# A change to a kernel

A Trainium2 kernel in raw Bass. Each change is traced through the code before it is run; then its result is given, and at the end why.

## The inputs

From the reference program:

~~~python
D_MODEL = 1024
BATCH = 1
SEQ = 256
DEPTH = 1
EPS = 1e-6
CONV_WIDTH = 4
N_BRANCHES = 3
GMLP_WIDTH = D_MODEL
GMLP_GROUPS = 8
GMLP_GROUP_DIM = GMLP_WIDTH // GMLP_GROUPS
GMLP_CHUNK = 128
LRU_WIDTH = D_MODEL
LRU_HEADS = 8
LRU_HEAD_DIM = LRU_WIDTH // LRU_HEADS
LRU_C = 8.0
SSD_WIDTH = D_MODEL
SSD_HEAD_DIM = 64
SSD_HEADS = SSD_WIDTH // SSD_HEAD_DIM
SSD_GROUPS = 4
SSD_HEADS_PER_GROUP = SSD_HEADS // SSD_GROUPS
SSD_STATE = 128
SSD_CHUNK = 128
SSD_CONV_DIM = SSD_WIDTH + 2 * SSD_GROUPS * SSD_STATE
MLP_HIDDEN = 4 * D_MODEL
GMLP_IN = 2 * GMLP_WIDTH
LRU_IN = 2 * LRU_WIDTH
SSD_IN = SSD_WIDTH + SSD_CONV_DIM + SSD_HEADS
GATE_IN = N_BRANCHES * D_MODEL
D_IN = GMLP_IN + LRU_IN + SSD_IN + GATE_IN
SPLIT_POINTS = (GMLP_IN,
                GMLP_IN + LRU_IN,
                GMLP_IN + LRU_IN + SSD_WIDTH,
                GMLP_IN + LRU_IN + SSD_WIDTH + SSD_CONV_DIM,
                GMLP_IN + LRU_IN + SSD_IN)
HEAD_DIM = 64
ATT_HEADS = 8
D_FF = 2816
def setup_inputs(seed=0):
    out = dict(first_inputs(seed))
    for name, value in second_inputs(seed + 1).items():
        if name != "x":
            out[name + "_2"] = value
    return out
def setup_inputs(seed=0):
    import zlib
    import numpy as np
    out = dict(_drawn_inputs(seed))
    spreads = {}
    factors = {'lru_b_r': 8.0,
     'lru_b_i': 6.653,
     'rwkv_w2_2': 2.798,
     'rwkv_k_k_2': 2.768,
     'rwkv_lnx_w_2': 3.679,
     'rwkv_lnx_b_2': 22.2,
     'ffn2_post_g_2': 3.543,
     'attn_out_g_2': 2.824,
     'rwkv_r_k_2': 2.892}
    for name, (base, spread) in spreads.items():
        noise = np.random.default_rng([zlib.crc32(name.encode()), seed]).standard_normal(out[name].shape)
        drawn = base * np.exp(spread * noise) if base else spread * noise
        out[name] = __import__('jax').numpy.asarray(drawn.astype(out[name].dtype))
    for name, factor in factors.items():
        out[name] = (out[name] * factor).astype(out[name].dtype)
    return out
~~~

## The kernel

This version passes the check below. Parts that the changes do not touch are left out, as marked.

~~~python
from contextlib import ExitStack
import numpy as np
import concourse.bass as bass
from concourse import mybir
F32 = mybir.dt.float32
F32R = mybir.dt.float32r
ALU = mybir.AluOpType
ACT = mybir.ActivationFunctionType
AX_X = mybir.AxisListType.X
P = 128
T = 256
D = 1024
# ... lines 13 to 15 left out
RING = 4
# ... lines 17 to 23 left out
HD = 64
AB = 4
RC = 64
NRC = T // RC
# ... lines 28 to 45 left out
        self.name, self.dram, self.first, self.n = name, dram, first, n
# ... lines 47 to 55 left out
    def seg(name, dram, first, n, operand, kt=KB):
# ... lines 57 to 100 left out
def tiles(eng, n, peel=False):
    first = 1 if peel else 0
    for i in range(first * RING):
        yield i, i % RING, i // RING
    groups = n // RING - first
    if groups > 1:
        with eng.Fori(first, first + groups) as q:
            for j in range(RING):
                yield q * RING + j, j, q
        done = n // RING * RING
    else:
        done = first * RING
    for i in range(done, n):
        yield i, i % RING, i // RING
# ... lines 115 to 119 left out
    def do(self, ins):
        ins.then_inc(self.sem, 1)
        self.n += 1
    def settle(self, back=0):
        self.eng.wait_ge(self.sem, self.n - back)
SMALL_EVENTS = (
    "x_in consts_in lru_w_in step_v step_a sq rms_mm rms_sqrt hi_ready lo_ready tiles_used evacuated "
    "act_out op_ready zeroed ssd_silu conv_done rs_col_mm dt_mm rs_ready sp_z sp_exp sp_ln sp_u adt acs_mm acs "
    "ds_exp xs_tr xs_ev b_tr b_ev cb_mm cbm xdec st_mm st_ev rb_mm e_min e_exp ex_exp mt ce y_mm y_ev "
    "yz gn_sq gn_mm gn_sqrt gn_done "
    "v_sum_mm v_cent v_sq v_var_mm v_sqrt v_scaled v_norm v_tr v_ev gws mix_mm mix_ev "
    "merged lru_conv ri_mm ri_sig lru_at lru_q lru_sqrt lru_done ssd_done "
    "hid_t hid_w "
    "x_final "
# ... lines 134 to 140 stand in the diff
    k = Kit()
    k.nc = nc
    def sb(name, shape, dtype=F32):
        return ctx.enter_context(nc.sbuf_tensor(name, shape, dtype))
    k.raw = sb("raw_ring", [P, RING, TILE])
    k.whi = sb("weight_hi", [P, RING, TILE], F32R)
    k.wlo = sb("weight_lo", [P, RING, TILE], F32R)
# ... lines 148 to 150 left out
    k.ident = sb("ident", [P, P])
    k.tri = sb("tri", [P, P])
    k.blk = sb("block_ones", [P, P])
# ... lines 154 to 164 left out
    k.arena = sb("arena", [P, arena_floats + 6 * KB * T])
# ... lines 166 to 171 left out
    k.slots = [ctx.enter_context(nc.psum_tensor(f"product{i}", [P, 512], F32)) for i in range(RING)]
    k.bank = [ctx.enter_context(nc.psum_tensor(f"bank{i}", [P, 512], F32)) for i in range(4)]
    k.half_bank = [k.bank, k.slots]
    k.landed = [ctx.enter_context(nc.semaphore(f"landed{i}")) for i in range(RING)]
    k.s = {name: ctx.enter_context(nc.semaphore(name)) for name in SMALL_EVENTS}
    k.segs = {g.name: g for g in plan()}
    k.total = sum(g.n for g in k.segs.values())
# ... lines 179 to 183 left out
    for name, _, buf in OPERANDS:
# ... lines 185 to 190 left out
    def region(start, blocks, width=T):
        return k.arena[:, start:start + blocks * width].rearrange("p (b t) -> p b t", b=blocks)
# ... lines 193 to 231 left out
    k.stack = sb("stacked_identity", [P, RC])
    k.us = region(0, 15)
# ... lines 234 to 237 left out
    k.kk = region(6144, 4)
    k.reset = k.arena[:, 20000:21024]
    k.bv = region(1024, 4)
    k.y_att = region(10784, 4)
    k.ia = region(11808, 8)
    k.lc = region(13856, 8)
    k.lx = region(15904, 8)
    k.en = region(17952, 8)
    k.kd = region(20000, 8)
    tail = arena_floats
    k.cbaq = k.arena[:, tail + 4096:tail + 12288].rearrange("p (w d b t) -> p w d b t", w=4, d=2, b=AB)
    k.att_v = region(tail, NCH, 512)
    k.att_s = region(tail + 1024, 2, 512)
# ... lines 251 to 266 stand in the diff
def col(k, name, b=0):
    c = COLS[name] + b
    return k.cols[:, c:c + 1]
class Small:
    def __init__(self, k):
# ... lines 272 to 292 left out
def sync_program(k, sp, a, out):
    for seg in k.segs.values():
        w = seg.kt * P
        for i, j, _ in tiles(sp, seg.n, peel=seg.start == 0):
            slot = (seg.start + j) % RING
            if seg.start or not isinstance(i, int) or i >= RING:
                sp.wait_ge(k.s["lo_ready"], i + (seg.start - RING + 1))
            src = a[seg.dram][at(sp, i + seg.first), :, :].rearrange("o p n -> p (o n)")
            sp.dma_start(k.raw[:, slot, 0:w], src).then_inc(k.landed[slot], 16)
    sp.wait_ge(k.s["out_done"], 1)
# ... lines 303 to 312 stand in the diff
    mm = k.nc.tensor.matmul
    for i, j, _ in tiles(pe, seg.n, peel=seg.start == 0):
        slot = (seg.start + j) % RING
        pe.wait_ge(k.s["lo_ready"], i + (seg.start + 1))
        if seg.start or not isinstance(i, int) or i >= RING:
            pe.wait_ge(k.s["evacuated"], i + (seg.start - RING + 1))
        w_hi, w_lo, ps = k.whi[:, slot, :], k.wlo[:, slot, :], k.slots[slot][:, 0:T]
# ... lines 320 to 327 left out
def column_sums(k, src, blocks, bank, weights=None):
    for b in range(blocks):
        last = k.nc.tensor.matmul(bank, (weights or k.ones)[:], src[:, b, :], start=b == 0, stop=b == blocks - 1)
    return last
def tensor_program(k, pe):
    s, mm, c = k.s, k.nc.tensor.matmul, Small(k)
    pe.wait_ge(s["consts_in"], 16 * CONST_DMAS)
    norms = [0]
    def rms_sums(src):
        norms[0] += 1
        pe.wait_ge(s["sq"], 2 * norms[0])
        column_sums(k, src, KB, k.bank[0][:, 0:T]).then_inc(s["rms_mm"], 1)
# ... lines 340 to 343 left out
        last = mm(k.bank[1][:, ch:ch + 1], k.rs[:, ch * P:(ch + 1) * P], k.ident[:, 0:1], start=True, stop=True)
    last.then_inc(s["rs_col_mm"], 1)
    op = k.made["hn"]
    for ch in range(NCH):
        tok = slice(ch * P, (ch + 1) * P)
# ... lines 349 to 358 left out
    mm(k.bank[1][:, 32:64], k.ones[:], c.adt, start=True, stop=True).then_inc(s["acs_mm"], 1)
# ... lines 360 to 370 left out
        last = k.nc.tensor.transpose(k.bank[2][:, g * P:(g + 1) * P], k.xc[:, 8 + g, 0:P], k.ident[:])
    last.then_inc(s["b_tr"], 1)
    for ch in range(NCH):
# ... lines 374 to 377 left out
        for g in range(GROUPS):
            tok = slice(ch * P, (ch + 1) * P)
# ... lines 380 to 449 left out
    for b in range(KB):
# ... lines 451 to 453 left out
        mm(k.bank[2 + b % 2][:, T:512], k.wi[:, b, :], k.xb[:, b, :], start=True, stop=True).then_inc(s["ri_mm"], 1)
# ... lines 455 to 460 left out
    for c1 in range(UP_CHUNKS):
# ... lines 462 to 468 left out
        for c1 in range(len(FF2_CHUNKS)):
# ... lines 470 to 477 left out
    def lora(which, src, banks, half=None):
        rows = slice(0, P) if half is None else slice(64 * half, 64 * half + 64)
# ... lines 480 to 486 left out
    lora(0, k.us[:, 12, :], k.bank[2:4], 1).then_inc(s["w_mm"], 1)
# ... lines 488 to 490 left out
    lora(1, k.us[:, 13, :], k.bank[2:4], 1).then_inc(s["a_mm"], 1)
    pe.wait_ge(s["rope_in"], 48)
    pe.wait_ge(s["evacuated"], k.segs["qkv"].start + 12)
    for b in range(8):
        last = mm(k.slots[b // 2][:, (b % 2) * T:(b % 2 + 1) * T], k.pre[:, 2, 0:P], k.qkv[:, b, :],
                  start=True, stop=True)
# ... lines 497 to 500 left out
    lora(2, k.us[:, 14, :], k.bank[0:2]).then_inc(s["g_mm"], 1)
    s4 = k.slots
    def by_head(out, lhs, rhs, start=True, stop=True):
        for rows in (slice(0, HD), slice(HD, P)):
            last = mm(out[rows], lhs[rows], rhs[rows], start=start, stop=stop)
        return last
# ... lines 507 to 523 left out
    for h in range(ATT_HEADS):
# ... lines 525 to 540 left out
        if h == 1:
            pe.wait_ge(s["kk_sq"], 1)
            for b in range(AB):
                last = mm(k.slots[b // 2][:, (b % 2) * T:(b % 2 + 1) * T], k.blk[:], k.en[:, b, :],
                          start=True, stop=True)
            last.then_inc(s["kk_mm"], 1)
        if h == 4:
            pe.wait_ge(s["kk_sqrt"], 1)
            pe.wait_ge(s["lw_scan"], 1)
            for c in range(NRC):
                for b in range(AB):
# ... lines 552 to 558 stand in the diff
            last = k.nc.tensor.transpose(k.slots[b // 2][:, (b % 2) * T + ch * P:(b % 2) * T + (ch + 1) * P],
                                         k.att_o[:, ch, b * P:(b + 1) * P], k.ident[:])
# ... lines 561 to 656 stand in the diff
        pe.wait_ge(s["y_norm"], n + 1)
        for b in range(AB):
            for c in chunks:
                last = by_head(s4[b // 2][:, (b % 2) * T + c * RC:(b % 2) * T + (c + 1) * RC], k.ytok[:, c, b, :],
                               k.stack[:])
    last.then_inc(s["y_fm"], 1)
    dense(k, pe, "out_2")
    rms_sums(k.sq)
    ffn("ffn2")
def vector_evacuate(k, v, name, write, first=0, last=None):
    seg = k.segs[name]
    last = seg.n if last is None else last
    for i, j, q in tiles(v, last - first):
        slot = (seg.start + first + j) % RING
        v.wait_ge(k.s["tiles_used"], i + (seg.start + first + 1))
        write(i + first, i + (seg.start + first), j, q, k.slots[slot][:, 0:T])
def vector_to_scalar(k, v, name, first=0, last=None):
    base = k.act_before[name]
    def write(i, t, j, q, product):
        if base or not isinstance(i, int) or i >= RING:
            v.wait_ge(k.s["act_out"], i + (base - RING + 1))
# ... lines 678 to 680 left out
def make_operand(k, v, steps, name, first, src, scalar=None):
    op = k.made[name]
    if op.free:
        v.wait_ge(k.s["tiles_used"], op.free)
    n = len(src)
    for b in range(n + 1):
        if b < n:
            hi = op.hi[:, first + b, :]
            if scalar is None:
                steps.do(k.nc.vector.tensor_copy(hi, src[b]))
            else:
                steps.do(k.nc.vector.tensor_scalar(hi, src[b], scalar(b), None, ALU.mult))
        if b > 0:
            steps.settle(1 if b < n else 0)
            hi, lo = op.hi[:, first + b - 1, :].bitcast(F32), op.lo[:, first + b - 1, :]
            if scalar is None:
                ins = k.nc.vector.tensor_tensor(lo, src[b - 1], hi, ALU.subtract)
            else:
                ins = k.nc.vector.scalar_tensor_tensor(lo, src[b - 1], scalar(b - 1), hi, ALU.mult, ALU.subtract)
            ins.then_inc(k.s["op_ready"], 1)
def vector_rms(k, v, steps, sem, value, dst=None):
# ... lines 702 to 704 left out
def conv(k, v, steps, src, dst, blocks, w, bias, n_blocks):
    for tap in range(4):
        for b in blocks:
            x, wt = src[:, b, tap:tap + T], col(k, w, tap * n_blocks + b)
# ... lines 709 to 713 left out
def gated_sum(k, v, gate, first=False):
    def write(i, t, j, q, product):
# ... lines 716 to 719 left out
        if not first:
            v.wait_ge(k.s["evacuated"], t + 1)
            k.nc.vector.tensor_tensor(m, m, g, ALU.add).then_inc(k.s["merged"], 1)
    return write
def vector_program(k, v):
    s, c, nv = k.s, Small(k), k.nc.vector
    st = Steps(v, s["step_v"])
# ... lines 727 to 815 left out
    nv.tensor_tensor(k.xdec.rearrange("p (h q) -> p h q", h=16), k.xdt[:, 0, :].rearrange("p (h q) -> p h q", h=16),
                     c.ds.unsqueeze(2).to_broadcast([P, 16, 64]), ALU.mult).then_inc(s["xdec"], 1)
    for ch in range(NCH):
        v.wait_ge(s["cb_mm"], ch + 1)
        nv.tensor_tensor(k.cbm[:, ch * 4:ch * 4 + 4, :], k.bank[3 - ch][:].rearrange("p (g t) -> p g t", g=4),
                         k.tri[:].unsqueeze(1).to_broadcast([P, 4, P]), ALU.mult).then_inc(s["cbm"], 1)
# ... lines 822 to 831 left out
    def y_out(b):
        v.wait_ge(s["y_mm"], 2 * b + 2)
        nv.scalar_tensor_tensor(k.xc[:, b, :], k.xc[:, b, :], col(k, "ssd_d", b), k.bank[2 + b % 2][:, 0:T],
                                ALU.mult, ALU.add).then_inc(s["y_ev"], 1)
# ... lines 836 to 870 left out
    for half in range(2):
        h4 = slice(4 * half, 4 * half + 4)
        nv.tensor_tensor(k.v[:, h4, :], k.v[:, h4, :], k.rv[:].unsqueeze(1).to_broadcast([P, 4, T]),
                         ALU.subtract).then_inc(s["v_cent"], 1)
# ... lines 875 to 883 left out
    nv.tensor_tensor(k.gws, k.gws, k.tri[:].unsqueeze(1).to_broadcast([P, 8, P]), ALU.mult).then_inc(s["gws"], 1)
    for n in range(4):
        v.wait_ge(s["mix_mm"], n + 1)
        two = slice(2 * n, 2 * n + 2)
        nv.tensor_tensor(k.gmix[:].rearrange("p (g c t) -> p g c t", g=2, c=NCH),
                         k.bank[n % 2][:].rearrange("p (g c t) -> p g c t", g=2, c=NCH),
                         k.bs[:, two, :].unsqueeze(2).to_broadcast([P, 2, NCH, P]), ALU.add).then_inc(s["mix_ev"], 1)
# ... lines 891 to 900 left out
    def lru(half):
        h4 = slice(4 * half, 4 * half + 4)
# ... lines 903 to 926 left out
    def add_to(dst, first=False):
# ... lines 928 to 935 left out
    def accumulate(name, dst, first=False):
        if not first:
            v.wait_ge(s["evacuated"], k.segs[name].start)
        vector_evacuate(k, v, name, add_to(dst, first))
        v.wait_ge(s["evacuated"], k.segs[name].start + 8)
# ... lines 941 to 948 left out
    def split_hidden(op, block, base, e):
# ... lines 950 to 954 left out
        nv.tensor_tensor(lo, hid, hi.bitcast(F32), ALU.subtract).then_inc(s["op_ready"], 1)
# ... lines 956 to 973 left out
    def scaled(dst, src, name, factor=None):
# ... lines 975 to 1016 left out
    sm = k.small
# ... lines 1018 to 1026 left out
    def plain(dst, offset=0):
# ... lines 1028 to 1032 left out
    v.wait_ge(s["evacuated"], k.segs["rwkv_in"].start + 15)
# ... lines 1034 to 1052 left out
    def kk_squares():
# ... lines 1054 to 1056 left out
        nv.tensor_tensor(k.en[:, 0:4, :], k.kk[:], k.kk[:], ALU.mult).then_inc(s["kk_sq"], 1)
# ... lines 1058 to 1065 left out
    def decay_before():
        st.settle()
        nv.tensor_tensor(wide(k.lx), wide(k.lc), wide(k.lw), ALU.subtract).then_inc(s["lw_scan"], 1)
# ... lines 1069 to 1076 left out
    def kk_norm(half):
        v.wait_ge(s["kk_sqrt"], 1)
        root = wide(k.en[:, 4 + 2 * half:6 + 2 * half, :])
        st.do(nv.tensor_scalar(root, root, 1e-12, None, ALU.max))
        st.settle()
        st.do(nv.reciprocal(wide(k.en[:, 2 * half:2 * half + 2, :]), root))
    def kk_and_a():
        st.settle()
        st.do(nv.tensor_tensor(k.kk[:], k.kk[:], k.en[:, 0:4, :], ALU.mult))
        st.settle()
        v.sem_inc(s["l_ex"], 1)
# ... lines 1088 to 1093 stand in the diff
        elif h == 1:
            decay_scans()
        elif h == 2:
            decay_before()
# ... lines 1098 to 1107 stand in the diff
    for n in range(4):
        two = k.qkv[:, 2 * n:2 * n + 2, :]
        st.do(nv.tensor_tensor(two, two, bc(k.pre[:, 0, :], 2), ALU.mult))
        o = k.att_s[:, n % 2, :].rearrange("p (b t) -> p b t", b=2)
        st.do(nv.tensor_tensor(o, k.slots[n][:].rearrange("p (b t) -> p b t", b=2), bc(k.pre[:, 1, :], 2), ALU.mult))
        st.settle()
        nv.tensor_tensor(two, two, o, ALU.add).then_inc(s["rope_ev"], 1)
    v.wait_ge(s["att_in"], 16)
    def attention_probabilities(h):
# ... lines 1117 to 1120 left out
        nv.scalar_tensor_tensor(sc, k.slots[2 + h % 2][:], HD ** -0.5, wide(k.att_mask), ALU.mult,
                                ALU.add).then_inc(s["s_ev"], 1)
# ... lines 1123 to 1139 left out
    st.do(nv.reciprocal(sm[:, 112:128], sm[:, 96:112]))
    st.settle()
    den = sm[:, 112:128].rearrange("p (h i) -> p i h", i=2)
    for it in range(NCH):
        o = k.att_o[:, it, :].rearrange("p (h q) -> p h q", h=8)
        st.do(nv.tensor_tensor(o, k.bank[it][:].rearrange("p (h q) -> p h q", h=8),
                               den[:, it, :].unsqueeze(2).to_broadcast([P, 8, 64]), ALU.mult))
    st.settle()
    sq = k.att_p.rearrange("p a b -> p (a b)")
    st.do(nv.tensor_tensor(sq, k.att_o.rearrange("p a b -> p (a b)"), k.att_o.rearrange("p a b -> p (a b)"), ALU.mult))
# ... lines 1150 to 1155 stand in the diff
    v.wait_ge(s["o_sqrt"], 1)
    st.do(nv.reciprocal(sm[:, 160:176], sm[:, 144:160]))
    st.settle()
    o = k.att_o.rearrange("p a (h q) -> p (a h) q", h=8)
    nv.tensor_tensor(o, o, sm[:, 160:176].unsqueeze(2).to_broadcast([P, 16, 64]), ALU.mult).then_inc(s["o_fin"], 1)
    v.wait_ge(s["ex_exp2"], 1)
    v.wait_ge(s["p_exp"], 1)
    v.wait_ge(s["g_mm"], 1)
    for d in range(2):
# ... lines 1165 to 1180 stand in the diff
    over4 = lambda x: x.unsqueeze(1).to_broadcast([P, 4, RC])
    stack4 = over4(k.stack[:])
    BEFORE, BEFORE_OR_SAME = 6, 7
# ... lines 1184 to 1214 stand in the diff
                                for c1 in range(256 + 32 * n, 288 + 32 * n, 8))
        wide4 = lambda x: x.unsqueeze(3).to_broadcast([P, 2, AB, RC])
        st.do(nv.tensor_reduce(mean, y, AX_X, ALU.add))
        st.settle()
        st.do(nv.tensor_scalar(mean, mean, 1.0 / HD, None, ALU.mult))
        st.settle()
        st.do(nv.tensor_tensor(y, y, wide4(mean), ALU.subtract))
        st.settle()
        st.do(nv.tensor_tensor(k.ysq, y, y, ALU.mult))
        st.settle()
        nv.tensor_reduce(var, k.ysq, AX_X, ALU.add).then_inc(s["y_sq"], 1)
        v.wait_ge(s["y_sqrt"], n + 1)
# ... lines 1227 to 1251 stand in the diff
                    v.wait_ge(s["t_ev"], 10 * j + 2 * level + h - 1)
                    nv.tensor_tensor(k.tc[:, h4(h), :], bank64(h, 1), k.tc[:, h4(h), :],
# ... lines 1254 to 1269 stand in the diff
            v.wait_ge(s["sa_mm"], 2 * j + h + 1)
            nv.tensor_copy(k.sa[:, h4(h), :], bank64(h, 0)).then_inc(s["sa_ev"], 1)
        if j + 1 < NRC:
            begin_inverse(j + 1)
            for h in range(2):
                v.wait_ge(s["ss_mm"], 2 * j + h + 1)
                w = wt[:, h4(h), chunk_of(h, j)].unsqueeze(2).to_broadcast([P, 4, RC])
                state, new = k.st[:, h4(h), :], bank64(h, 1)
# ... lines 1278 to 1284 left out
        for h in range(2):
# ... lines 1286 to 1289 left out
            ins.then_inc(s["y_taken"], 1)
    v.wait_ge(s["y_taken"], 2 * NRC)
# ... lines 1292 to 1309 left out
def scalar_segment(k, act, name, work=None, first=0, last=None, every=1):
    seg = k.segs[name]
    last = seg.n if last is None else last
# ... lines 1313 to 1318 left out
    for i, j, q in counted:
        t0 = seg.start + first + ahead
        if not isinstance(i, int) or t0 + i < k.total:
            slot = (t0 + j) % RING
            act.wait_ge(k.landed[slot], q * 16 + 16 * ((t0 + j) // RING + 1))
            if seg.start + first or not isinstance(i, int) or i >= 1:
                act.wait_ge(k.s["tiles_used"], i + (t0 - RING + 1))
            k.nc.scalar.activation(k.whi[:, slot, :], k.raw[:, slot, :], ACT.Copy).then_inc(k.s["hi_ready"], 1)
# ... lines 1327 to 1329 left out
def scalar_function(k, act, name, func, dst, bias=None, first=0):
    base = k.act_before[name]
    def work(i, j, q):
        o = dst[:, at(act, i), :].rearrange("p o t -> p (o t)")
        src = k.pre[:, (base + first + j) % RING, :]
# ... lines 1335 to 1341 left out
def scalar_program(k, act, a):
    s, c, na = k.s, Small(k), k.nc.scalar
    st = Steps(act, s["step_a"])
    f = na.activation
    act.dma_start(k.x[:], a["x"]).then_inc(s["x_in"], 16)
    for dst, name in ((k.cols[:], "cols"), (k.ones[:], "ones"), (k.ident[:], "ident"), (k.tri[:], "tri"),
                      (k.wdt[:], "w_dt"), (Small(k).dtb_alog, "dt_rows"), (k.gws, "gmlp_w"), (k.bs, "gmlp_b"),
                      (k.blk[:], "blk"), (k.stack[:], "stack")):
        act.dma_start(dst, a[name]).then_inc(s["consts_in"], 16)
    for t in range(RING - 1):
        act.wait_ge(k.landed[t], 16)
        f(k.whi[:, t, :], k.raw[:, t, :], ACT.Copy).then_inc(s["hi_ready"], 1)
    act.wait_ge(s["x_in"], 16)
    norms = [0]
    def root_mean_square(src, sq):
        for half in range(2):
            h4 = slice(4 * half, 4 * half + 4)
            f(sq[:, h4, :], src[:, h4, :], ACT.Square).then_inc(s["sq"], 1)
# ... lines 1360 to 1367 left out
    def silu(n):
        act.wait_ge(s["conv_done"], n + 1)
        h4 = slice(4 * n, 4 * n + 4)
        f(k.xc[:, h4, :], k.xc[:, h4, :], ACT.Silu).then_inc(s["ssd_silu"], 1)
# ... lines 1372 to 1388 left out
    f(k.bt, k.bank[2][:], ACT.Copy).then_inc(s["b_ev"], 1)
    for half in range(2):
        act.wait_ge(s["st_mm"], half + 1)
        f(k.state[:, half * 512:half * 512 + 512], k.bank[(1, 2)[half]][:], ACT.Copy).then_inc(s["st_ev"], 1)
# ... lines 1393 to 1405 left out
    for half in range(2):
        h4 = slice(4 * half, 4 * half + 4)
        act.wait_ge(s["v_cent"], half + 1)
        f(k.gm_sq[:, h4, :], k.v[:, h4, :], ACT.Square).then_inc(s["v_sq"], 1)
# ... lines 1410 to 1412 left out
    for b in range(KB):
        act.wait_ge(s["v_scaled"], b + 1)
        f(k.v[:, b, :], k.v[:, b, :], ACT.Identity, bias=col(k, "gmlp_ln_b", b)).then_inc(s["v_norm"], 1)
    scalar_segment(k, act, "gate_c", scalar_function(k, act, "gate_c", ACT.Sigmoid, k.g, ("b_gate", 16)))
    for n in range(4):
        act.wait_ge(s["v_tr"], n + 1)
        ch, half = n // 2, n % 2
        f(k.vt[:, ch, half * 512:half * 512 + 512], k.bank[n % 2][:], ACT.Copy).then_inc(s["v_ev"], 1)
# ... lines 1421 to 1425 left out
    for b in range(KB):
        act.wait_ge(s["ri_mm"], b + 1)
        f(k.r[:, b, :], k.bank[2 + b % 2][:, 0:T], ACT.Sigmoid, bias=col(k, "lru_b_r", b)).then_inc(s["ri_sig"], 1)
        f(k.i[:, b, :], k.bank[2 + b % 2][:, T:512], ACT.Sigmoid, bias=col(k, "lru_b_i", b)).then_inc(s["ri_sig"], 1)
# ... lines 1430 to 1437 left out
    def root(half):
        h4 = slice(4 * half, 4 * half + 4)
        act.wait_ge(s["lru_q"], half + 1)
        f(k.t[:, h4, :], k.t[:, h4, :], ACT.Sqrt).then_inc(s["lru_sqrt"], 1)
# ... lines 1442 to 1470 left out
    act.wait_ge(s["tiles_used"], k.segs["ffn1_down2"].start + 8)
# ... lines 1472 to 1480 left out
    f(k.us[:, 12, :], k.us[:, 12, :], ACT.Tanh).then_inc(s["lora_in"], 1)
    f(k.us[:, 14, :], k.us[:, 14, :], ACT.Sigmoid).then_inc(s["lora_in"], 1)
    def sigmoids(dst, mm_event, bias, event):
        act.wait_ge(s[mm_event], 1)
        for n in range(8):
            f(dst[:, n, :], k.bank[n // 2][:, (n % 2) * T:(n % 2 + 1) * T], ACT.Sigmoid,
              bias=col(k, bias, n)).then_inc(s[event], 1)
# ... lines 1488 to 1493 left out
        last = f(k.gout[:, 2 * n:2 * n + 2, :], k.bank[n][:].rearrange("p (b t) -> p b t", b=2), ACT.Copy)
    last.then_inc(s["g_ev"], 1)
    for ch in range(NCH):
        act.wait_ge(s["vt_tr"], ch + 1)
        f(k.att_v[:, ch, :], k.slots[ch][:], ACT.Copy).then_inc(s["vt_ev"], 1)
    sm = k.small
    for h in range(ATT_HEADS):
# ... lines 1501 to 1514 left out
        if h == 5:
            act.wait_ge(s["v_tok_mm"], 1)
            for n in range(2):
                f(k.vtok[:, 2 * n:2 * n + 2].rearrange("p c b v -> p (c b v)"), k.slots[n][:],
                  ACT.Copy).then_inc(s["v_tok_ev"], 1)
    act.wait_ge(s["l_ex"], 1)
    f(k.en, k.lc, ACT.Exp, scale=-1.0).then_inc(s["n_exp"], 1)
    f(k.lx, k.lx, ACT.Exp).then_inc(s["ex_exp2"], 1)
    act.wait_ge(s["n_exp"], 1)
    f(k.lc, k.lc, ACT.Exp).then_inc(s["p_exp"], 1)
    act.wait_ge(s["o_sq"], 1)
    f(sm[:, 144:160], sm[:, 128:144], ACT.Sqrt, bias=k.eps[:, 0:1], scale=1.0 / HD).then_inc(s["o_sqrt"], 1)
    bank64 = lambda h, n: k.half_bank[h][n][:, 0:4 * RC].rearrange("p (u t) -> p u t", u=4)
    def y_root(n):
        c0 = 256 + 32 * n
# ... lines 1530 to 1545 stand in the diff
                    f(k.xs[:, 4 * h:4 * h + 4, :], bank64(h, 3), ACT.Copy).then_inc(s["x_ev"], 1)
            if j == NRC - 1 and level == 2:
                y_root(0)
    y_root(1)
    scalar_segment(k, act, "out_2")
    next_norm(k.f)
    ffn("ffn2")
def second_constants():
    p, t = np.arange(P), np.arange(T)
    half = HD // 2
# ... lines 1556 to 1565 left out
    for d in range(2):
        before = (s < r) if d == 0 else (s > r)
        levels = [before & (s // (2 << n) == r // (2 << n)) & (s >> n != r >> n) for n in range(6)]
        by_direction += levels + [before, before | (s == r)]
    masks = np.concatenate([np.tile(np.asarray(m, np.float32), (2, 1)) for m in by_direction], axis=1)
    return {
# ... lines 1572 to 1575 left out
        "stack": np.tile(np.eye(RC, dtype=np.float32), (2, 1)),
    }
def build_program(nc, a, out):
    with ExitStack() as ctx:
# ... lines 1580 to 1582 left out
        def _(sp):
            sync_program(k, sp, a, out)
        @block.gpsimd
        def _(pool):
            gpsimd_program(k, pool)
        @block.scalar
        def _(act):
            scalar_program(k, act, a)
        @block.vector
        def _(v):
            vector_program(k, v)
        @block.tensor
        def _(pe):
            tensor_program(k, pe)
def weight_tiles(w):
    rows, cols = w.shape
# ... lines 1599 to 1658 left out
~~~

## The check

Each version is built for the chip and then run in the instruction-level simulator with its race detector on. The run must end, and the outputs must be finite and agree with the reference within bounds. A version can fail by a data race, a semaphore race, a deadlock, NaN or inf, wrong values, a read of memory that it has not written, or a refusal by the build. The simulator fills memory that was never written with NaN and refuses most reads of bytes that still belong to an earlier tile. The race detector takes semaphore waits and drains, with what follows from them, as order. Queue order serves between TensorE's matmuls and transposes, except in the row-tile case below; on another engine it does not order a compute instruction's write after an earlier compute instruction's read, whatever the distance. It also counts as data races, when nothing orders them, two engines on one PSUM bank and 32-partition quadrant, reads included; two matmuls from different row tiles of one tiling mode into one bank and quadrant; and two Pool instructions in which different Q7 cores both read or both write the same 16 partitions, the cores being counted from each operand's start partition. A wait on an engine's compute instruction covers its earlier compute instructions. Most reads of SBUF or PSUM bytes last written under another tensor's name are refused, padding included.

## Change 1, to the kernel above

~~~diff
--- before.py
+++ after.py
@@ -134,7 +134,7 @@
     "rope_in att_in rwkv_in masks_in shifted lora_in w_mm w_sig a_mm a_sig g_mm g_ev kk_sq kk_mm kk_sqrt "
     "lw_scan l_ex ex_exp2 n_exp p_exp bonus_in bonus_mm rope_mm rope_ev "
     "vt_tr vt_ev s_mm s_ev s_red s_exp p_tr p_ev o_mm o_sq o_sqrt o_fin o_tr "
-    "v_tok_mm v_tok_ev cbaq_made gb_mm gc_mm gb_ev gc_ev y_taken tok_tr tok_ev zn u_mm uc_ev t_mm t_ev tt_mm tt_ev bonus_ev "
+    "v_tok_mm v_tok_ev cbaq_made z_made za_made zq_made z_cleared gb_mm gc_mm gb_ev gc_ev y_taken tok_tr tok_ev zn u_mm uc_ev zu_ev ztt t_mm t_ev tt_mm tt_ev bonus_ev "
     "x_mm x_ev sa_mm sa_ev yy_mm yy_ev ss_mm ss_ev y_sq y_sqrt y_norm y_fm out_done"
 ).split()
 def allocate(nc, ctx):
@@ -251,16 +251,19 @@
     k.att_p = region(tail + 2048, 2, 512)
     k.att_o = region(tail + 3072, NCH, 512)
     k.att_mask = region(22048, 2)
-    unit = lambda n: region(11808 + 512 * n, 8, RC)
+    units = lambda start, width: region(start, 8, width)
     k.vtok = k.arena[:, 4096:5120].rearrange("p (c b v) -> p c b v", b=AB, c=NRC)
     k.masks = k.arena[:, 5120:6144]
     k.levels = k.masks.rearrange("p (d m t) -> p d m t", d=2, m=8)
+    k.zc, k.zb, k.za, k.zq = units(6144, P), units(0, P), units(2048, P), units(7712, P)
+    k.ysq = k.arena[:, 7168:7680].rearrange("p (c b v) -> p c b v", b=AB, c=2)
     k.ytok = k.arena[:, 8736:9760].rearrange("p (c b v) -> p c b v", b=AB, c=NRC)
-    k.ysq = k.arena[:, 9760:10272].rearrange("p (c b v) -> p c b v", b=AB, c=2)
-    k.nt, k.tc, k.ttc, k.uc, k.xs, k.sa, k.st, k.aac, k.aqc, k.aqb = (unit(n) for n in range(10))
-    k.zn = [unit(10), unit(11)]
-    k.tok = k.arena[:, 17952:18976].rearrange("p (n u f) -> p n u f", n=2, u=8)
-    k.bonus = k.kk
+    k.xs, k.sa = units(9760, RC), units(10272, RC)
+    k.st, k.nt, k.tc, k.ttc = (units(11808 + 512 * n, RC) for n in range(4))
+    k.ztt, k.uc, k.zu, k.zn = units(13856, P), units(14880, RC), units(15392, P), units(16416, P)
+    k.zaac, k.zaqc, k.zaqb = (units(17440 + 1024 * n, P) for n in range(3))
+    k.ctok, k.btok = units(20512, P), units(21536, P)
+    k.bonus = region(tail + 4096, 4)
     k.yf = region(7712, 4)
     k.lora = k.arena[:, tail + 10240:tail + 11776].rearrange("p (w n) -> p w n", w=3)
     return k
@@ -303,10 +306,18 @@
     sp.dma_start(out, k.x[:]).then_inc(k.s["x_in"], 16)
     sp.wait_ge(k.s["x_in"], 32)
 def gpsimd_program(k, pool):
-    for t, slot, _ in tiles(pool, k.total):
-        pool.wait_ge(k.s["hi_ready"], t + 1)
-        k.nc.gpsimd.tensor_tensor(k.wlo[:, slot, :], k.raw[:, slot, :], k.whi[:, slot, :].bitcast(F32),
-                                  ALU.subtract).then_inc(k.s["lo_ready"], 1)
+    def low_parts(first, last):
+        for i, j, _ in tiles(pool, last - first):
+            slot = (first + j) % RING
+            pool.wait_ge(k.s["hi_ready"], i + (first + 1))
+            k.nc.gpsimd.tensor_tensor(k.wlo[:, slot, :], k.raw[:, slot, :], k.whi[:, slot, :].bitcast(F32),
+                                      ALU.subtract).then_inc(k.s["lo_ready"], 1)
+    before_rwkv = k.segs["out_2"].start + RING - 1
+    low_parts(0, before_rwkv)
+    pool.wait_ge(k.s["cbaq_made"], 1)
+    for z in (k.zn, k.zaac, k.zaqc, k.zaqb, k.zu):
+        k.nc.gpsimd.memset(z, 0.0).then_inc(k.s["z_cleared"], 1)
+    low_parts(before_rwkv, k.total)
 def dense(k, pe, name):
     seg = k.segs[name]
     op = k.made[seg.operand]
@@ -552,7 +563,14 @@
                     last = by_head(s4[c // 2][:, (c % 2) * T + b * RC:(c % 2) * T + (b + 1) * RC],
                                    k.us[:, 8 + b, c * RC:(c + 1) * RC], k.stack[:])
             last.then_inc(s["v_tok_mm"], 1)
-    pe.wait_ge(s["v_tok_ev"], 2)
+        if h == 5:
+            pe.wait_ge(s["v_tok_ev"], 2)
+            pe.wait_ge(s["bonus_in"], 1)
+            for b in range(AB):
+                last = mm(s4[b // 2][:, (b % 2) * T:(b % 2 + 1) * T], k.blk[:], k.bonus[:, b, :],
+                          start=True, stop=True)
+            last.then_inc(s["bonus_mm"], 1)
+    pe.wait_ge(s["bonus_ev"], 2)
     pe.wait_ge(s["o_fin"], 1)
     for b in range(AB):
         for ch in range(NCH):
@@ -561,96 +579,92 @@
     last.then_inc(s["o_tr"], 1)
     def block_chunk(u, j):
         return u % 4, (j if u < 4 else NRC - 1 - j)
-    def products(name, n, bank, j):
+    def products(name, z, bank, j):
         for h in range(2):
             for u in range(4 * h, 4 * h + 4):
                 b, c = block_chunk(u, j)
-                tok = slice(c * RC, (c + 1) * RC)
-                last = by_head(k.half_bank[h][bank][:, (u % 4) * P:(u % 4 + 1) * P].rearrange("p (w t) -> p w t", w=2),
-                               k.cbaq[:, n, h, b, tok], k.cbaq[:, 2:4, h, b, tok])
+                last = mm(k.half_bank[h][bank][:, (u % 4) * P:(u % 4 + 1) * P].rearrange("p (w t) -> p w t", w=2),
+                          z[:, u, :], k.cbaq[:, 2:4, h, b, c * RC:(c + 1) * RC], start=True, stop=True)
             last.then_inc(s[name], 1)
     def per_unit(h, bank, lhs, rhs):
         for u in range(4 * h, 4 * h + 4):
-            last = by_head(k.half_bank[h][bank][:, (u % 4) * RC:(u % 4 + 1) * RC], lhs[:, u, :], rhs(u))
+            last = mm(k.half_bank[h][bank][:, (u % 4) * RC:(u % 4 + 1) * RC], lhs[:, u, :], rhs(u),
+                      start=True, stop=True)
         return last
-    pe.wait_ge(s["cbaq_made"], 1)
-    products("gb_mm", 1, 3, 0)
+    pe.wait_ge(s["z_made"], 2)
+    products("gb_mm", k.zb, 3, 0)
     for j in range(NRC):
         for h in range(2):
             if j:
                 pe.wait_ge(s["sa_ev"], 2 * j)
             pe.wait_ge(s["zn"], 12 * j + h + 1)
-            per_unit(h, 0, k.zn[0], lambda u: k.stack[:]).then_inc(s["u_mm"], 1)
+            per_unit(h, 0, k.zn, lambda u: k.stack[:]).then_inc(s["u_mm"], 1)
         if j:
             pe.wait_ge(s["ss_ev"], 2 * j)
-        products("gc_mm", 0, 1, j)
+        products("gc_mm", k.zc, 1, j)
         if j:
             pe.wait_ge(s["y_taken"], 2 * j)
-        for h in range(2):
-            for n in range(2):
+        for n, z in enumerate((k.zc, k.zb)):
+            for h in range(2):
+                if n == 1:
+                    pe.wait_ge(s["tok_ev"], 4 * j + h + 1)
                 for u in range(4 * h, 4 * h + 4):
-                    b, c = block_chunk(u, j)
-                    last = by_head(k.half_bank[h][2][:, n * T + (u % 4) * RC:n * T + (u % 4 + 1) * RC],
-                                   k.cbaq[:, n, h, b, c * RC:(c + 1) * RC], k.stack[:])
-            last.then_inc(s["tok_tr"], 1)
+                    last = k.nc.tensor.transpose(k.half_bank[h][2][:, (u % 4) * P:(u % 4 + 1) * P], z[:, u, :],
+                                                 k.ident[:])
+                last.then_inc(s["tok_tr"], 1)
         for level in range(1, 6):
             for h in range(2):
                 pe.wait_ge(s["zn"], 12 * j + 2 * level + h + 1)
                 pe.wait_ge(s["t_ev"], 10 * j + 2 * level + h - 1)
-                per_unit(h, 0, k.zn[level % 2], lambda u: k.tc[:, u, :]).then_inc(s["u_mm"], 1)
+                per_unit(h, 0, k.zn, lambda u: k.tc[:, u, :]).then_inc(s["u_mm"], 1)
             if level == 5:
                 if j:
+                    pe.wait_ge(s["za_made"], j)
                     pe.wait_ge(s["ss_ev"], 2 * j)
                 for h in range(2):
                     pe.wait_ge(s["gb_ev"], 2 * j + h + 1)
-                    if j == 0:
-                        pe.wait_ge(s["bonus_ev"], h + 1)
                     for u in range(4 * h, 4 * h + 4):
                         b, c = block_chunk(u, j)
                         o = k.half_bank[h][3][:, (u % 4) * RC:(u % 4 + 1) * RC]
                         if j:
-                            by_head(o, k.cbaq[:, 2, h, b, c * RC:(c + 1) * RC], k.st[:, u, :], True, False)
-                        last = by_head(o, k.aac[:, u, :], k.vtok[:, c, b, :], j == 0, True)
+                            mm(o, k.za[:, u, :], k.st[:, u, :], start=True, stop=False)
+                        last = mm(o, k.zaac[:, u, :], k.vtok[:, c, b, :], start=j == 0, stop=True)
                     last.then_inc(s["x_mm"], 1)
             for h in range(2):
-                pe.wait_ge(s["tt_ev"], 12 * j + 2 * level + h - 1)
+                pe.wait_ge(s["ztt"], 12 * j + 2 * level + h - 1)
                 if level == 1:
                     pe.wait_ge(s["gc_ev"], 2 * j + h + 1)
-                    pe.wait_ge(s["tok_ev"], 2 * j + h + 1)
-                pe.wait_ge(s["uc_ev"], 10 * j + 2 * level + h - 1)
+                    pe.wait_ge(s["tok_ev"], 4 * j + h + 3)
                 if level < 5:
-                    per_unit(h, 1, k.ttc, lambda u: k.uc[:, u, :]).then_inc(s["t_mm"], 1)
-                per_unit(h, 2, k.uc, lambda u: k.ttc[:, u, :]).then_inc(s["tt_mm"], 1)
-            if j == 0 and level == 2:
-                pe.wait_ge(s["bonus_in"], 1)
-                pe.wait_ge(s["gb_ev"], 2)
-                for h in range(2):
-                    for b in (2 * h, 2 * h + 1):
-                        last = mm(k.half_bank[h][3][:, (b % 2) * T:(b % 2 + 1) * T], k.blk[:], k.bonus[:, b, :],
-                                  start=True, stop=True)
-                    last.then_inc(s["bonus_mm"], 1)
+                    pe.wait_ge(s["uc_ev"], 8 * j + 2 * level + h - 1)
+                    per_unit(h, 1, k.ztt, lambda u: k.uc[:, u, :]).then_inc(s["t_mm"], 1)
+                pe.wait_ge(s["zu_ev"], 10 * j + 2 * level + h - 1)
+                per_unit(h, 2, k.zu, lambda u: k.ttc[:, u, :]).then_inc(s["tt_mm"], 1)
         for h in range(2):
-            pe.wait_ge(s["tt_ev"], 12 * j + h + 11)
+            pe.wait_ge(s["ztt"], 12 * j + h + 11)
             pe.wait_ge(s["x_ev"], 2 * j + h + 1)
-            per_unit(h, 0, k.ttc, lambda u: k.xs[:, u, :]).then_inc(s["sa_mm"], 1)
+            per_unit(h, 0, k.ztt, lambda u: k.xs[:, u, :]).then_inc(s["sa_mm"], 1)
         if j + 1 < NRC:
-            products("gb_mm", 1, 3, j + 1)
+            pe.wait_ge(s["z_made"], 2 * j + 4)
+            products("gb_mm", k.zb, 3, j + 1)
         for h in range(2):
             pe.wait_ge(s["sa_ev"], 2 * j + h + 1)
             for u in range(4 * h, 4 * h + 4):
                 b, c = block_chunk(u, j)
                 o = k.half_bank[h][1][:, (u % 4) * RC:(u % 4 + 1) * RC]
-                by_head(o, k.tok[:, 0, u, :], k.vtok[:, c, b, :], True, False)
-                last = by_head(o, k.tok[:, 1, u, :], k.sa[:, u, :], False, True)
+                mm(o, k.ctok[:, u, :], k.vtok[:, c, b, :], start=True, stop=False)
+                last = mm(o, k.btok[:, u, :], k.sa[:, u, :], start=False, stop=True)
             last.then_inc(s["ss_mm"], 1)
+        if j:
+            pe.wait_ge(s["zq_made"], j)
         for h in range(2):
             for u in range(4 * h, 4 * h + 4):
                 b, c = block_chunk(u, j)
                 o = k.half_bank[h][2][:, (u % 4) * RC:(u % 4 + 1) * RC]
-                by_head(o, k.aqc[:, u, :], k.vtok[:, c, b, :], True, False)
+                mm(o, k.zaqc[:, u, :], k.vtok[:, c, b, :], start=True, stop=False)
                 if j:
-                    by_head(o, k.cbaq[:, 3, h, b, c * RC:(c + 1) * RC], k.st[:, u, :], False, False)
-                last = by_head(o, k.aqb[:, u, :], k.sa[:, u, :], False, True)
+                    mm(o, k.zq[:, u, :], k.st[:, u, :], start=False, stop=False)
+                last = mm(o, k.zaqb[:, u, :], k.sa[:, u, :], start=False, stop=True)
             last.then_inc(s["yy_mm"], 1)
     pe.wait_ge(s["y_taken"], 2 * NRC)
     for n, chunks in enumerate(((1, 2), (0, 3))):
@@ -1088,6 +1102,20 @@
         for d in range(2):
             st.do(nv.scalar_tensor_tensor(k.ia[:, 4 * d:4 * d + 4, :], k.ia[:, 4 * d:4 * d + 4, :], -1.0, k.kk[:],
                                           ALU.mult, ALU.mult))
+    def bonus():
+        st.settle()
+        st.do(nv.tensor_tensor(k.bonus[:], k.kd[:, 0:4, :], k.kd[:, 4:8, :], ALU.add))
+        st.settle()
+        for b in range(AB):
+            st.do(nv.tensor_scalar(k.bonus[:, b, :], k.bonus[:, b, :], col(k, "rwkv_r_k_2", b), 0.5,
+                                   ALU.mult, ALU.mult))
+        st.settle()
+        nv.tensor_tensor(k.bonus[:], k.bonus[:], k.us[:, 0:4, :], ALU.mult).then_inc(s["bonus_in"], 1)
+    def bonus_values():
+        v.wait_ge(s["bonus_mm"], 1)
+        for n in range(2):
+            nv.tensor_tensor(k.bv[:, 2 * n:2 * n + 2, :], k.slots[n][:].rearrange("p (b t) -> p b t", b=2),
+                             k.us[:, 8 + 2 * n:10 + 2 * n, :], ALU.mult).then_inc(s["bonus_ev"], 1)
     def rwkv_inputs(h):
         if h == 0:
             kk_squares()
@@ -1098,10 +1126,15 @@
         elif h == 3:
             directed_keys(0)
             directed_keys(1)
-        elif h < 6:
-            kk_norm(h - 4)
+        elif h == 4:
+            kk_norm(0)
+            bonus()
+        elif h == 5:
+            kk_norm(1)
         elif h == 6:
             kk_and_a()
+        elif h == 8:
+            bonus_values()
     v.wait_ge(s["rope_in"], 48)
     bc = lambda x, n: x.unsqueeze(1).to_broadcast([P, n, x.shape[-1]])
     v.wait_ge(s["rope_mm"], 4)
@@ -1150,6 +1183,7 @@
     st.settle()
     nv.tensor_reduce(sm[:, 128:144], sq.rearrange("p (g q) -> p g q", q=64), AX_X, ALU.add).then_inc(s["o_sq"], 1)
     v.wait_ge(s["n_exp"], 1)
+    v.wait_ge(s["bonus_mm"], 1)
     c_, b_, a_, q_ = (k.cbaq[:, n].rearrange("p d b t -> p (d b) t") for n in range(4))
     st.do(nv.tensor_tensor(c_, k.kd[:], k.en[:], ALU.mult))
     st.do(nv.tensor_tensor(b_, k.ia[:], k.en[:], ALU.mult))
@@ -1165,16 +1199,16 @@
         d4 = slice(4 * d, 4 * d + 4)
         st.do(nv.tensor_tensor(a_[:, d4, :], k.kk[:], k.lx[:, d4, :], ALU.mult))
         st.do(nv.tensor_tensor(q_[:, d4, :], k.us[:, 0:4, :], k.lc[:, d4, :], ALU.mult))
+    wt = sm[:, 176:208].rearrange("p (u c) -> p u c", u=8)
+    for d, at_end in ((0, RC - 1), (1, 0)):
+        st.do(nv.tensor_copy(wt[:, 4 * d:4 * d + 4, :],
+                             k.lc[:, 4 * d:4 * d + 4, :].rearrange("p b (c t) -> p b c t", c=NRC)[:, :, :, at_end]))
     st.settle()
     v.sem_inc(s["cbaq_made"], 1)
     v.wait_ge(s["o_tr"], 1)
     for b in range(AB):
         st.do(nv.tensor_scalar(k.y_att[:, b, :], k.slots[b // 2][:, (b % 2) * T:(b % 2 + 1) * T],
                                col(k, "attn_out_g_2", b), None, ALU.mult))
-    wt = sm[:, 176:208].rearrange("p (u c) -> p u c", u=8)
-    for d, at_end in ((0, RC - 1), (1, 0)):
-        st.do(nv.tensor_copy(wt[:, 4 * d:4 * d + 4, :],
-                             k.lc[:, 4 * d:4 * d + 4, :].rearrange("p b (c t) -> p b c t", c=NRC)[:, :, :, at_end]))
     v.wait_ge(s["masks_in"], 32)
     st.settle()
     h4 = lambda h: slice(4 * h, 4 * h + 4)
@@ -1184,31 +1218,45 @@
     bank64 = lambda h, n: k.half_bank[h][n][:, 0:4 * RC].rearrange("p (u t) -> p u t", u=4)
     bank128 = lambda h, n: k.half_bank[h][n][:].rearrange("p (u w t) -> p u w t", u=4, w=2)
     chunk_of = lambda h, j: j if h == 0 else NRC - 1 - j
+    blk2 = k.blk[:].rearrange("p (h t) -> p h t", h=2)
+    def spread_inputs(z, n, j):
+        for h in range(2):
+            c1 = chunk_of(h, j)
+            dst, src = z[:, h4(h), :], k.cbaq[:, n, h, :, c1 * RC:(c1 + 1) * RC]
+            last = nv.tensor_tensor(dst.rearrange("p n (h t) -> p n h t", h=2),
+                                    src.unsqueeze(2).to_broadcast([P, 4, 2, RC]),
+                                    blk2.unsqueeze(1).to_broadcast([P, 4, 2, RC]), ALU.mult)
+            if h == 0:
+                st.do(last)
+        return last
+    def on_diagonal(dst, h, src, other, op):
+        for g in range(2):
+            rows = slice(HD * g, HD * g + HD)
+            last = nv.tensor_tensor(dst[rows, h4(h), HD * g:HD * g + HD], src[rows], other[rows], op)
+            if g == 0:
+                st.do(last)
+        return last
     def masked(dst, src, h, mask):
-        return nv.tensor_tensor(dst[:, h4(h), :], src, over4(k.levels[:, h, mask]), ALU.mult)
+        return on_diagonal(dst, h, src, over4(k.levels[:, h, mask]), ALU.mult)
     def level_part(j, level, h):
-        masked(k.zn[level % 2], k.nt[:, h4(h), :], h, level).then_inc(s["zn"], 1)
+        masked(k.zn, k.nt[:, h4(h), :], h, level).then_inc(s["zn"], 1)
     def begin_inverse(j):
         for h in range(2):
             v.wait_ge(s["gb_mm"], 2 * j + h + 1)
-            st.do(masked(k.nt, bank128(h, 3)[:, :, 0, :], h, BEFORE))
+            st.do(nv.tensor_tensor(k.nt[:, h4(h), :], bank128(h, 3)[:, :, 0, :], over4(k.levels[:, h, BEFORE]),
+                                   ALU.mult))
         for h in range(2):
-            st.settle(1 - h)
+            st.settle()
             level_part(j, 0, h)
         for h in range(2):
+            st.do(nv.tensor_tensor(k.ttc[:, h4(h), :], k.nt[:, h4(h), :], over4(k.levels[:, h, 0]), ALU.mult))
+        ident4 = k.ident[:].unsqueeze(1).to_broadcast([P, 4, P])
+        for h in range(2):
             v.wait_ge(s["zn"], 12 * j + h + 1)
-            nv.tensor_tensor(k.ttc[:, h4(h), :], k.zn[0][:, h4(h), :], stack4, ALU.add).then_inc(s["tt_ev"], 1)
-    def bonus():
-        st.do(nv.tensor_tensor(k.kd[:, 0:4, :], k.kd[:, 0:4, :], k.kd[:, 4:8, :], ALU.add))
-        st.settle()
-        for b in range(AB):
-            st.do(nv.tensor_scalar(k.kd[:, b, :], k.kd[:, b, :], col(k, "rwkv_r_k_2", b), 0.5, ALU.mult, ALU.mult))
-        st.settle()
-        nv.tensor_tensor(k.bonus[:], k.kd[:, 0:4, :], k.us[:, 0:4, :], ALU.mult).then_inc(s["bonus_in"], 1)
-    def bonus_values(h):
-        v.wait_ge(s["bonus_mm"], h + 1)
-        nv.tensor_tensor(k.bv[:, 2 * h:2 * h + 2, :], k.half_bank[h][3][:].rearrange("p (b t) -> p b t", b=2),
-                         k.us[:, 8 + 2 * h:10 + 2 * h, :], ALU.mult).then_inc(s["bonus_ev"], 1)
+            nv.tensor_tensor(k.ztt[:, h4(h), :], k.zn[:, h4(h), :], ident4, ALU.add).then_inc(s["ztt"], 1)
+        st.settle()
+        for h in range(2):
+            nv.tensor_tensor(k.ttc[:, h4(h), :], k.ttc[:, h4(h), :], stack4, ALU.add).then_inc(s["tt_ev"], 1)
     def y_norm(n):
         y = (k.ytok[:, 1:3], k.ytok[:, 0:4:3])[n]
         mean, var, root, inv = (sm[:, c1:c1 + 8].rearrange("p (c b) -> p c b", c=2)
@@ -1227,25 +1275,37 @@
         st.do(nv.reciprocal(inv, root))
         st.settle()
         nv.tensor_tensor(y, y, wide4(inv), ALU.mult).then_inc(s["y_norm"], 1)
+    spread_inputs(k.zc, 0, 0).then_inc(s["z_made"], 1)
+    spread_inputs(k.zb, 1, 0).then_inc(s["z_made"], 1)
+    v.wait_ge(s["z_cleared"], 5)
     begin_inverse(0)
     for j in range(NRC):
         for h in range(2):
             v.wait_ge(s["u_mm"], 12 * j + h + 1)
             nv.tensor_tensor(k.tc[:, h4(h), :], bank64(h, 0), stack4, ALU.add).then_inc(s["t_ev"], 1)
         for h in range(2):
+            v.wait_ge(s["ztt"], 12 * j + h + 1)
             level_part(j, 1, h)
         for h in range(2):
             v.wait_ge(s["gc_mm"], 2 * j + h + 1)
-            st.do(masked(k.aac, bank128(h, 1)[:, :, 0, :], h, BEFORE))
-            masked(k.aqc, bank128(h, 1)[:, :, 1, :], h, BEFORE_OR_SAME).then_inc(s["gc_ev"], 1)
-        for h in range(2):
-            masked(k.aqb, bank128(h, 3)[:, :, 1, :], h, BEFORE_OR_SAME).then_inc(s["gb_ev"], 1)
+            st.do(masked(k.zaac, bank128(h, 1)[:, :, 0, :], h, BEFORE))
+            masked(k.zaqc, bank128(h, 1)[:, :, 1, :], h, BEFORE_OR_SAME).then_inc(s["gc_ev"], 1)
         for level in range(1, 6):
             if level < 5:
                 for h in range(2):
-                    v.wait_ge(s["u_mm"], 12 * j + 2 * level + h - 1)
-                    v.wait_ge(s["tt_ev"], 12 * j + h + 1)
+                    v.wait_ge(s["u_mm"], 12 * j + 2 * level + h + 1)
                     level_part(j, level + 1, h)
+            if level == 1:
+                for h in range(2):
+                    masked(k.zaqb, bank128(h, 3)[:, :, 1, :], h, BEFORE_OR_SAME).then_inc(s["gb_ev"], 1)
+            elif level == 2 and j:
+                spread_inputs(k.za, 2, j).then_inc(s["za_made"], 1)
+            elif level in (3, 4) and j + 1 < NRC:
+                v.wait_ge(s["tok_tr"], 4 * j + 4)
+                n = level - 3
+                spread_inputs((k.zc, k.zb)[n], n, j + 1).then_inc(s["z_made"], 1)
+            elif level == 5 and j:
+                spread_inputs(k.zq, 3, j).then_inc(s["zq_made"], 1)
             for h in range(2):
                 if level < 5:
                     v.wait_ge(s["t_mm"], 8 * j + 2 * level + h - 1)
@@ -1254,16 +1314,12 @@
                                      ALU.add).then_inc(s["t_ev"], 1)
                 v.wait_ge(s["tt_mm"], 10 * j + 2 * level + h - 1)
                 v.wait_ge(s["tt_ev"], 12 * j + 2 * level + h - 1)
+                on_diagonal(k.ztt, h, bank64(h, 2), k.ttc[:, h4(h), :], ALU.add).then_inc(s["ztt"], 1)
+                v.wait_ge(s["ztt"], 12 * j + 2 * level + h + 1)
                 nv.tensor_tensor(k.ttc[:, h4(h), :], bank64(h, 2), k.ttc[:, h4(h), :],
                                  ALU.add).then_inc(s["tt_ev"], 1)
-            if j == 0:
-                if level == 1:
-                    bonus()
-                elif level == 2:
-                    make_operand(k, v, st, "y_mix", 0, [k.y_att[:, b, :] for b in range(AB)])
-                elif level == 3:
-                    bonus_values(0)
-                    bonus_values(1)
+            if j == 0 and level == 2:
+                make_operand(k, v, st, "y_mix", 0, [k.y_att[:, b, :] for b in range(AB)])
             if j == NRC - 1 and level == 2:
                 y_norm(0)
         for h in range(2):
@@ -1530,16 +1586,23 @@
         act.wait_ge(s["y_sq"], n + 1)
         f(sm[:, c0 + 16:c0 + 24], sm[:, c0 + 8:c0 + 16], ACT.Sqrt, bias=k.eps[:, 1:2],
           scale=1.0 / HD).then_inc(s["y_sqrt"], 1)
-    act.wait_ge(s["cbaq_made"], 1)
+    act.wait_ge(s["z_cleared"], 5)
     for j in range(NRC):
-        for h in range(2):
-            act.wait_ge(s["tok_tr"], 2 * j + h + 1)
-            f(k.tok[:, :, 4 * h:4 * h + 4, :], k.half_bank[h][2][:].rearrange("p (n u t) -> p n u t", n=2, u=4),
-              ACT.Copy).then_inc(s["tok_ev"], 1)
+        for n, tok in enumerate((k.ctok, k.btok)):
+            for h in range(2):
+                act.wait_ge(s["tok_tr"], 4 * j + 2 * n + h + 1)
+                f(tok[:, 4 * h:4 * h + 4, :], k.half_bank[h][2][:].rearrange("p (u t) -> p u t", u=4),
+                  ACT.Copy).then_inc(s["tok_ev"], 1)
         for level in range(1, 6):
             for h in range(2):
+                h4 = slice(4 * h, 4 * h + 4)
                 act.wait_ge(s["u_mm"], 12 * j + 2 * level + h + 1)
-                f(k.uc[:, 4 * h:4 * h + 4, :], bank64(h, 0), ACT.Copy).then_inc(s["uc_ev"], 1)
+                if level < 5:
+                    f(k.uc[:, h4, :], bank64(h, 0), ACT.Copy).then_inc(s["uc_ev"], 1)
+                for g in range(2):
+                    rows = slice(HD * g, HD * g + HD)
+                    last = f(k.zu[rows, h4, HD * g:HD * g + HD], bank64(h, 0)[rows], ACT.Copy)
+                last.then_inc(s["zu_ev"], 1)
             if level == 5:
                 for h in range(2):
                     act.wait_ge(s["x_mm"], 2 * j + h + 1)
~~~

### Trace

1. Hunks in order.
   - Event list: adds `z_made za_made zq_made z_cleared zu_ev ztt`.
   - Layout: 128-wide `zc, zb, za, zq, ztt, zu, zn, zaac, zaqc, zaqb, ctok, btok`; `xs`, `sa`, `ysq` move; `bonus` goes to `tail + 4096`.
   - Pool: the loop is split at `before_rwkv`; five memsets follow `cbaq_made`.
   - TensorE: bonus matmuls move to `h == 5`; the chunk loop uses full 128-row operands; several waits change.
   - Vector: bonus moves into `rwkv_inputs`, `wt` moves earlier, and there are `spread_inputs`, `on_diagonal` and a new level loop.
   - ScalarE: four transposed copies per chunk, `uc` only below level 5, `zu` by halves.

2. Layout in floats: `zb` 0–1024, `za` 2048–3072, `zc` 6144–7168, `ysq` 7168–7680, `zq` 7712–8736, `ytok` to 9760, `xs` to 10272, `sa` to 10784, `y_att` to 11808, `st/nt/tc/ttc` to 13856, `ztt` to 14880, `uc` to 15392, `zu` to 16416, `zn` to 17440, `zaac/zaqc/zaqb` to 20512, `ctok` to 21536, `btok` to 22560. None overlap. What the left-out lines keep at 7168–7680 is not shown. All of it is one tensor, so no name changes hands.

3. Are the old tenants dead? `zu` to `btok` cover `lc`, `lx`, `en`, `kd`. Their last vector reads are the `cbaq` products and the moved `wt` copies, and `st.settle()` stands before `v.sem_inc(s["cbaq_made"], 1)`. Pool waits for that, and ScalarE waits `z_cleared` 5, which follows it. `zc` over `kk` and `zb` over `us[0:4]` are written by the vector engine after the same settle. Ordered.

4. Pool split: the first part ends at `out_2.start + 3`. If ScalarE rounds tiles three ahead, as its prologue of `RING - 1` suggests, those are the tiles ready before `out_2` runs, so the block on `cbaq_made` starves nobody. Slot `(first + j) % RING` and wait `i + (first + 1)` agree with the global tile number.

5. Bonus: `st.settle()` precedes the sum of `kd`; `bonus_in` lets TensorE at `h == 5` write slots 0 and 1 after `v_tok_ev` 2. The later write of `c_` over the same floats follows `v.wait_ge(s["bonus_mm"], 1)`. `o_tr` reuses the slots after `bonus_ev` 2. That needs `rwkv_inputs(8)` to be called; the attention loop is left out, so whether it is cannot be read.

6. Algebra: `z[:, u, :]` is block diagonal by `blk2`, so a K=128 matmul gives rows 64g+t summed over group g only, as `by_head` did. The off-diagonal halves of `zn`, `zaac`, `zaqc`, `zaqb`, `zu` are zeros from the memsets, and `ztt` is fully written from `zn` plus identity. Values are finite. Partition starts are 0 and 64, equal on both sides.

7. Counters, j = 0. `zn`: 1,2 at level 0, then two per level to 12. `t_ev`: 1,2, then to 10. `ztt` and `tt_ev`: 1,2 in `begin_inverse`, then to 12. `uc_ev` 8, `zu_ev` 10, `tok_ev` 4 per chunk. The wait formulas fit these; at j = 3, `zn` runs from 37 to 48.

8. Single `zn`: level 2 is written after `u_mm` 3 and 4, which are the level 1 reads. Level 1 is written after `u_mm` 2 and after `ztt` 1 and 2, the vector's own reads. Closed.

9. `zu` and bank 0: the next `u_mm` follows `tt_mm` in TensorE's order, and TensorE waited `zu_ev` before each `tt_mm`. ScalarE rewrites `zu` only after that `u_mm`. Closed.

10. Removed wait: TensorE used to wait `tt_ev` at `12 * j + 2 * level + h - 1` before reading `ttc`. Now the wait is on `ztt` with the same number. That suits `ztt` as the stationary operand, but `per_unit(h, 2, k.zu, lambda u: k.ttc[:, u, :])` still reads `ttc`. On the vector engine the order is `on_diagonal(k.ztt, ...)` with the `ztt` increment, then `v.wait_ge(s["ztt"], ...)`, and only then the write of `k.ttc` with `tt_ev`. So `ztt` is raised before the `ttc` write starts. Does another wait cover it?

11. Level 1: `ttc` is finished by `tt_ev` 1 and 2, and the vector then raises `t_ev` 1 and 2, which TensorE awaits before the level 1 `u_mm`. Covered.
   - Level 2, h = 0: the level 1 update of half 0 is followed by `t_ev` 4, awaited before `u_mm` of half 1. Covered.
   - Level 2, h = 1: the write is the level 1, h = 1 update with `tt_ev` 4. TensorE's waits before the read are `zn` 6 (raised at the top of level 1), `t_ev` 4 (raised earlier in the same h = 1 pass), `ztt` 4 (the instruction just before the write), `uc_ev` 4 and `zu_ev` 4. ScalarE's two rest on `u_mm` 6, which needs only `zn` 6 and `t_ev` 4. None follows the `ttc` write.

12. Could a later vector event reach TensorE first? The level 2 `level_part(j, 3, h)` raises `zn` 7 and 8, awaited only at level 3's `u_mm`, after this read. No TensorE line in this loop, all of it printed, waits on `tt_ev`. The same gap recurs for h = 1 at levels 3, 4 and 5: `gb_ev` and `za_made` at level 5 come from levels 1 and 2. The engines are independent processors ordered only through semaphores, as the Trainium skill's "Trainium Architecture — The Big Picture" says.

13. Remaining places: `ztt` is read by `sa_mm` after `ztt` 12j+11+h, correct. `zc`/`zb` are respread after `tok_tr` 4j+4, behind the products and transposes reading them. `btok` transposes wait `tok_ev` 4j+h+1 before reusing bank 2. `za_made` j and `zq_made` j match their single increments. No cycle shows in the printed waits.

14. Weighing: the `ttc` read of half 1 at level 2, first at j = 0, has no order against the vector write of the same 256 floats on 128 partitions. That is so on every schedule, so the race detector should report it before wrong values matter. A hang over `h == 8` depends on unseen lines and is less likely. The forecast is a data race on `ttc` between VectorE and TensorE.

Verdict before the run: it fails with a data race (chance of passing: 6 in 100).

### Result

The version failed with a data race.

~~~text
RaceCondition: Single-core race (core 0)
READ(arena) without proper synchronization with prior op WRITE(arena) which is DVE instruction #1055, but this READ is only synchronized with DVE instructions through #1054.
Prior Instruction I-6814 : DVE TensorTensor wait:S[ztt]>=4 out=[dt.float32@arena_set+13600:[[34880, 128], [1, 256]]] in=[dt.float32@product2_set:[[512, 128], [1, 256]], dt.float32@arena_set+13600:[[34880, 128], [1, 256]]] op=AluOpType.add  update:S[tt_ev]++1
Current Instruction I-12908 :  PE Matmult wait:S[zu_ev]>=4 out=[dt.float32@product2_set:[[512, 128], [1, 64]]] in=[dt.float32@arena_set+13600:[[34880, 128], [1, 64]], dt.float32@arena_set+15904:[[34880, 128], [1, 128]]] start_tensor_calc=True stop_tensor_calc=True tile_size=(128, 128) tile_position=(0, 0) 
Prior Instruction Traceback:
  File
~~~

## Trying a fix

Steps 10 to 12 found it: 13600 is half 1 of `ttc`, 15904 half 1 of `zu`, and `ztt` 4 and `zu_ev` 4 precede `tt_ev` 4. Waiting on `tt_ev` before the `tt_mm` reads orders `ttc` and the second `bank64(h, 2)` read at every level.

~~~diff
--- before.py
+++ after.py
@@ -640,4 +640,5 @@
                     per_unit(h, 1, k.ztt, lambda u: k.uc[:, u, :]).then_inc(s["t_mm"], 1)
                 pe.wait_ge(s["zu_ev"], 10 * j + 2 * level + h - 1)
+                pe.wait_ge(s["tt_ev"], 12 * j + 2 * level + h - 1)
                 per_unit(h, 2, k.zu, lambda u: k.ttc[:, u, :]).then_inc(s["tt_mm"], 1)
         for h in range(2):
~~~

`tt_ev` rises twice in `begin_inverse` and twice at each of five levels, so 12 * j + 2 * level + h - 1 names the previous level's write of the same half. That write needs only the previous `tt_mm`, so no cycle arises. The final `ttc` update is covered by `sa_ev` before bank 2 is reused. The remaining risk is a second fault in unprinted lines, such as the `rwkv_inputs(8)` call or values packed at shared floats; the printed counts hold, which favours a pass. Chance of passing: 83 in 100.

The patched version passed the check.

The pass confirms that the new wait closes this race, and the check found no deadlock and no further fault; it was not run on a chip. It cures the fault and gives up only the overlap of `tt_mm` with an unfinished `ttc` update.

Two claims fail. `zu_ev` 4 does not "precede" `tt_ev` 4: they are unordered. Nor is "only the previous `tt_mm`" right: below level 5 `t_mm` is awaited too.

## Why change 1 failed

Before the change, `pe.wait_ge(s["tt_ev"], 12 * j + 2 * level + h - 1)` protected this read; the change put `ztt` in its place. The rule that decides, that between two engines only waits and what follows from them give order, is the check's, and the Trainium skill's "Trainium Architecture — The Big Picture" agrees.

By the code, a chip could be harmed too (not run): a stale `ttc` can be read. The vector update also reads the bank that the matmul writes, and "PSUM — Partial Sum Buffer" says that such an overlap raises `PSUM_COLLISION`.

The trace in hindsight. The forecast was right, by the right cause. Step 11 decided it, with `ztt` 4 raised "just before the write"; steps 10 and 12 recount correctly, the gap at levels 3 to 5 included.

Step 3 errs in "`zu` to `btok` cover `lc`, `lx`, `en`, `kd`": `zu` starts at 15392, so only the last 512 floats of `lc` lie there, and 22048–22560 is `att_mask`.

The trace missed the bank: the same pair also meets on `product2_set`.

Step 4 guessed ScalarE's lead, and step 5 left `h == 8` open; the patched version, with both unaltered, settles that neither hangs. Step 2's doubt about 7168–7680 showed no fault there.

To carry over. When a change splits one buffer into two copies written by successive instructions, and a wait is renamed to the event of the first copy, list every read that the old wait guarded, and the PSUM bank that the second write still reads.
